# A change to a kernel

A Trainium2 kernel in raw Bass. Each change is traced through the code before it is run; then its result is given, and at the end why.

## The inputs

From the reference program:

~~~python
D_MODEL = 1024
BATCH = 1
SEQ = 1024
DEPTH = 1
CHUNK = 64
Q_BLOCK = 128
EPS = 1e-6
POOL_WIDTH = D_MODEL // 4
POOL_WINDOWS = (2, 4, 8, 16)
POOL_GROUPS = len(POOL_WINDOWS)
POOL_GROUP = POOL_WIDTH // POOL_GROUPS
GLA_WIDTH = D_MODEL // 4
GLA_HEADS = 4
GLA_HEAD_DIM = GLA_WIDTH // GLA_HEADS
GLA_GATE_RANK = 16
GLA_TAU = 16.0
FOX_WIDTH = D_MODEL - POOL_WIDTH - GLA_WIDTH
FOX_HEAD_DIM = 64
FOX_HEADS = FOX_WIDTH // FOX_HEAD_DIM
D_FF = ((-(-8 * D_MODEL // 3)) + 255) // 256 * 256
IN_SIZES = (POOL_WIDTH,
            GLA_WIDTH, GLA_WIDTH, GLA_WIDTH, GLA_WIDTH,
            GLA_GATE_RANK,
            FOX_WIDTH, FOX_WIDTH, FOX_WIDTH,
            FOX_HEADS)
IN_WIDTH = sum(IN_SIZES)
CTX_LEN = 256
GRID_W = 64
N_MIXERS = 3
N_ATTN = (DEPTH + 2) // N_MIXERS
N_FNET = (DEPTH + 1) // N_MIXERS
N_RWKV = DEPTH // N_MIXERS
NORM_EPS = 1e-6
DA_HEADS = 8
DA_HEAD_DIM = D_MODEL // DA_HEADS // 2
ROPE_BASE = 10000.0
SUBLN_EPS = 1e-5
FN_GROUPS = 8
def setup_inputs(seed=0):
    out = dict(first_inputs(seed))
    for name, value in second_inputs(seed + 1).items():
        if name != "x":
            out[name + "_2"] = value
    return out
def setup_inputs(seed=0):
    import zlib
    import numpy as np
    out = dict(_drawn_inputs(seed))
    spreads = {}
    factors = {'ln1': 3.414,
     'b_a': 3.943,
     'gla_gn': 8.0,
     'ln2': 4.226,
     'ln_f': 2.736,
     'ctx_2': 4.021,
     'c_ctx_2': 2.996,
     'norm_gain_2': 8.0,
     'ada_b_2': 3.912,
     'final_gain_2': 7.858,
     'da_lam_q_2': 8.0,
     'da_lam_k_2': 8.0,
     'da_subln_gain_2': 22.206}
    for name, (base, spread) in spreads.items():
        noise = np.random.default_rng([zlib.crc32(name.encode()), seed]).standard_normal(out[name].shape)
        drawn = base * np.exp(spread * noise) if base else spread * noise
        out[name] = jnp.asarray(drawn.astype(out[name].dtype))
    for name, factor in factors.items():
        out[name] = (out[name] * factor).astype(out[name].dtype)
    return out
~~~

## The kernel

This version passes the check below. Parts that the changes do not touch are left out, as marked.

~~~python
import math
from contextlib import ExitStack
import numpy as np
import concourse.bass as bass
from concourse import mybir
F32 = mybir.dt.float32
F32R = mybir.dt.float32r
U32 = mybir.dt.uint32
ACT = mybir.ActivationFunctionType
ALU = mybir.AluOpType
AX = mybir.AxisListType
P = 128
D = 1024
KT = D // P
SEQ = 1024
NT = SEQ // P
HALF = SEQ // 2
CTX = 256
NKEY = SEQ + CTX
NKT = NKEY // P
DH = 64
HEADS2 = 8
D_FF = 2816
FT = D_FF // P
CHUNK = 64
NCH = SEQ // CHUNK
# ... lines 27 to 34 left out
class Steps:
    def __init__(self, eng, sem, per=0, i=0):
        self.eng, self.sem, self.base, self.n, self.per = eng, sem, i * per, 0, per
# ... lines 38 to 41 left out
    def end(self):
        assert self.n == self.per, (self.n, self.per)
class Core:
    def __init__(self, nc, ctx, dram):
        self.nc, self.ctx, self.d, self.sems = nc, ctx, dram, []
        self.hh = self.sb("h_hi", [P, KT, SEQ], F32R)
        self.hl = self.sb("h_lo", [P, KT, SEQ], F32R)
        self.raw = self.sb("w_raw", [P, 2, D], F32)
        self.wh = self.sb("w_hi", [P, 2, D], F32R)
        self.wl = self.sb("w_lo", [P, 2, D], F32R)
        self.cols = self.sb("cols_sb", [P, NCOLS], F32)
        self.ident = self.sb("ident", [P, P], F32)
        self.mods = self.sb("mods", [P, 24, 2], F32)
        self.eps = self.sb("eps_col", [P, 2], F32)
        self.neglam = self.sb("neglam", [P, 1], F32)
        self.subg = self.sb("subg", [P, 1], F32)
        self.psum = ctx.enter_context(nc.psum_tensor("psum", [P, 8 * 512], F32))
        self.ps = [self.psum[:, i * 512:(i + 1) * 512] for i in range(8)]
    def sb(self, name, shape, dt):
        return self.ctx.enter_context(self.nc.sbuf_tensor(name, shape, dt))
    def sem(self, name):
        self.sems.append(self.nc.alloc_semaphore(name))
# ... lines 64 to 68 left out
class Phase:
    def __init__(self, core, name):
        self.core, self.name, self.stack = core, name, ExitStack()
# ... lines 72 to 76 left out
    def sb(self, name, shape, dt):
        return self.stack.enter_context(self.core.nc.sbuf_tensor(f"{self.name}_{name}", shape, dt))
    def sem(self, name):
        return self.core.sem(f"{self.name}_{name}")
class Weights:
    def __init__(self, ph, core, bufs, last, pieces):
        self.core, self.bufs, self.last, self.pieces = core, bufs, last, pieces
        self.loaded = [ph.sem(f"w_loaded{b}") for b in range(2)]
        self.hi = [ph.sem(f"w_hi{b}") for b in range(2)]
        self.lo = [ph.sem(f"w_lo{b}") for b in range(2)]
        self.piece_done = ph.sem("piece_done")
        self.uses = [max(bufs.count(b), 1) for b in range(2)]
    def nth(self, i, c):
        b = self.bufs[c]
        return i * self.uses[b] + self.bufs[:c].count(b)
    def load(self, sync, i, c, src):
        b = self.bufs[c]
        sync.wait_ge(self.lo[b], self.nth(i, c) + 1)
        sync.dma_start(self.core.raw[:, b, :], src).then_inc(self.loaded[b], 16)
    def round_hi(self, act, i, c):
        b = self.bufs[c]
        act.wait_ge(self.loaded[b], self.nth(i, c) * 16 + 16)
        before = [x for x in range(c) if self.bufs[x] == b]
        if before:
            act.wait_ge(self.piece_done, (i + 1) * self.pieces + self.last[before[-1]] + 1)
        else:
            final = [x for x in range(len(self.bufs)) if self.bufs[x] == b][-1]
            act.wait_ge(self.piece_done, i * self.pieces + self.last[final] + 1)
        act.activation(self.core.wh[:, b, :], self.core.raw[:, b, :], ACT.Copy).then_inc(self.hi[b], 1)
    def start_lo(self, pool):
        for b in range(2):
            pool.sem_inc(self.lo[b], 1)
    def subtract_lo(self, pool, i, c):
        b = self.bufs[c]
        pool.wait_ge(self.hi[b], self.nth(i, c) + 1)
        pool.tensor_tensor(self.core.wl[:, b, :], self.core.raw[:, b, :], self.core.wh[:, b, :].bitcast(F32),
                           ALU.subtract).then_inc(self.lo[b], 1)
    def start_pieces(self, pe):
        pe.sem_inc(self.piece_done, self.pieces)
# ... lines 116 to 130 stand in the diff
    def __init__(self, ph, core, y, hi, lo, groups, width, gain, bias=None):
        self.core, self.y, self.hi_t, self.lo_t = core, y, hi, lo
        self.groups, self.width, self.gain, self.bias = groups, width, gain, bias
        self.ready = ph.sem("y_ready")
        self.turned = ph.sem("h_turned")
        self.hi = ph.sem("h_hi")
        self.lo = ph.sem("h_lo")
        self.tmp_done = ph.sem("h_tmp")
        self.tmp = ph.sb("h_tmp", [P, 2, width * P], F32) if bias else None
    def pe(self, pe, g):
        pe.wait_ge(self.ready, g + 1)
        for k in range(KT):
            n = g * KT + k
            if n >= 4:
                pe.wait_ge(self.lo, n - 3)
            for t in range(self.width):
                last = pe.transpose(self.core.ps[n % 4][:, t * P:(t + 1) * P],
                                    self.y[:, g * self.width + t, k * P:(k + 1) * P], self.core.ident[:, :])
            last.then_inc(self.turned, 1)
    def act(self, act, g):
        w = self.width * P
        for k in range(KT):
            n = g * KT + k
            act.wait_ge(self.turned, n + 1)
            act.activation(self.hi_t[:, k, g * w:(g + 1) * w], self.core.ps[n % 4][:, 0:w], ACT.Identity,
                           scale=self.gain(k), bias=self.bias(k) if self.bias else 0.0).then_inc(self.hi, 1)
    def dve(self, dve, g):
        w = self.width * P
        for k in range(KT):
            n = g * KT + k
            dve.wait_ge(self.hi, n + 1)
            src, hi, lo = self.core.ps[n % 4][:, 0:w], self.hi_t[:, k, g * w:(g + 1) * w], self.lo_t[:, k, g * w:(g + 1) * w]
# ... lines 163 to 172 left out
def modulation(core):
    nc, d = core.nc, core.d
    with Phase(core, "mod") as ph:
# ... lines 176 to 181 left out
        with nc.Block() as block:
# ... lines 183 to 211 left out
            def _(dve):
# ... lines 213 to 228 left out
                for j in range(2):
                    last = dve.tensor_tensor(core.mods[:, :, j], core.mods[:, :, j], core.cols[:, C_ADA:C_ADA + 24], ALU.add)
                step(last)
                for j in range(2):
                    last = dve.scalar_tensor_tensor(core.mods[:, 8:16, j], core.mods[:, 8:16, j], 1.0,
                                                    core.cols[:, C_NG:C_NG + KT], ALU.add, ALU.mult)
                step(last)
def norm_of_input(core):
    nc, d = core.nc, core.d
    with Phase(core, "in") as ph:
        y = ph.sb("y", [P, NT, D], F32)
        sq = ph.sb("sq", [P, D], F32)
# ... lines 241 to 277 left out
def gates_and_pool(core, mix, la, tbase, rf):
    nc, d, ps = core.nc, core.d, core.ps
    with Phase(core, "gate") as ph:
# ... lines 281 to 290 left out
        ws = Weights(ph, core, [0, 1, 0], [1, 3, 5], 6)
        s_c, s_gaf, s_u, s_pool = ph.sem("consts"), ph.sem("gaf_copied"), ph.sem("u_copied"), ph.sem("pool_step")
# ... lines 293 to 295 left out
        with nc.Block() as block:
# ... lines 297 to 305 left out
            def _(act):
# ... lines 307 to 312 left out
                for n, (func, scale, bias) in enumerate(((ACT.Abs, 1.0, core.cols[32:40, C_BF:C_BF + 1]),
                                                         (ACT.Exp, -1.0, 0.0), (ACT.Ln, 1.0, 1.0))):
                    act.wait_ge(s_gaf, 2) if n == 0 else act.wait_ge(s_fact, n)
                    act.activation(fl[32:40, 0, :], gaf[32:40, :] if n == 0 else fl[32:40, 0, :], func,
                                   bias=bias, scale=scale).then_inc(s_fact, 1)
# ... lines 318 to 331 left out
                for n in range(4):
                    c, hf = n // 2, n % 2
                    act.wait_ge(s_pm, n + 1)
                    act.activation(mix[:, c, hf * HALF:(hf + 1) * HALF], ps[4 + n % 2][:, :], ACT.Copy,
                                   scale=core.cols[:, C_POOL + c:C_POOL + c + 1]).then_inc(s_pev, 1)
# ... lines 337 to 412 left out
    nc, d, ps = core.nc, core.d, core.ps
# ... lines 414 to 426 left out
        ob, sq = qi, qx
        reset = e
        state = lambda pr: chunks(la[:, pr, :])
        ws = Weights(ph, core, [0, 1] * 4, [2 * c + 1 for c in range(8)], 16)
        s_c, s_ev, s_att0 = ph.sem("consts"), ph.sem("copied"), ph.sem("att_zeroed")
# ... lines 432 to 435 left out
        chunks = lambda ap: ap.rearrange("p (n c) -> p n c", c=CHUNK)
# ... lines 437 to 601 left out
    nc, d, ps = core.nc, core.d, core.ps
# ... lines 603 to 606 left out
        v = [ph.sb(n, [P, NT, P], F32R) for n in ("v_hi", "v_lo")]
        vT = ph.sb("v_feat", [P, SEQ], F32)
# ... lines 609 to 611 left out
        pt = [ph.sb(n, [P, 2, HALF], F32R) for n in ("pt_hi", "pt_lo")]
# ... lines 613 to 618 left out
        ws = Weights(ph, core, [0, 1, 0], [1, 3, 5], 6)
# ... lines 620 to 699 left out
                dve.sem_inc(s["pt_lo"], 2)
# ... lines 701 to 757 left out
                pe.sem_inc(s["pt_turned"], 12)
                pe.sem_inc(s["pv_done"], 2)
# ... lines 760 to 793 left out
                    def turn(h, g, kt):
                        n = nth_pt(i, h, g, kt)
                        if kt == 0:
                            pe.wait_ge(s["scaled"], i * UNITS + h * 8 + 4 * g + 6)
                        pe.wait_ge(s["pt_lo"], n + 1)
                        for b in range(max(kt - 4 * g, 0), 4):
                            last = pe.transpose(ps[4 + kt % 2][:, b * P:(b + 1) * P],
                                                slot(4 * g + b)[:, kt * P:(kt + 1) * P], core.ident[:, :])
                        last.then_inc(s["pt_turned"], 1)
                    def times_v(h, g, kt):
                        n = nth_pt(i, h, g, kt)
                        c0 = max(kt - 4 * g, 0) * P
                        if kt == 0:
                            pe.wait_ge(s["o_read"], i * 4 + h * 2 + g + 1)
                        pe.wait_ge(s["pt_lo"], n + 3)
                        out, b = ps[6 + g][:, c0:HALF], kt % 2
                        pe.matmul(out, v[0][:, kt, :], pt[0][:, b, c0:HALF], start=(kt == 0), stop=False)
                        pe.matmul(out, v[0][:, kt, :], pt[1][:, b, c0:HALF], start=False, stop=False)
                        pe.matmul(out, v[1][:, kt, :], pt[0][:, b, c0:HALF], start=False, stop=(kt == nkt[g] - 1))\
                          .then_inc(s["pv_done"], 1)
# ... lines 814 to 829 left out
        self.core, self.feat, self.w_src = core, feat, w_src
        self.wh = ph.sb("w_all_hi", [P, KT, D], F32R)
        self.wl = ph.sb("w_all_lo", [P, KT, D], F32R)
# ... lines 833 to 857 left out
        ps, hh, hl = self.core.ps, self.core.hh, self.core.hl
# ... lines 859 to 880 left out
        sq = ph.sb("sq", [P, D], F32)
# ... lines 882 to 940 left out
    nc, d, ps = core.nc, core.d, core.ps
    with Phase(core, "gu") as ph:
        ws = Weights(ph, core, [0, 1], [1, 3], 4)
# ... lines 944 to 983 left out
def down(core, hid):
    nc, d = core.nc, core.d
    with Phase(core, "down") as ph:
# ... lines 987 to 1008 left out
        with nc.Block() as block:
            @block.sync
            def _(sync):
# ... lines 1012 to 1014 left out
                for g in range(2):
                    def body(i, first, last):
                        for b in range(2):
                            sync.wait_ge(wlo, g * FT + 2 * i + b + 1)
                            sync.dma_start(core.raw[:, b, :], d["w_down"][2 * i + b, :, :]).then_inc(loaded[b], 16)
# ... lines 1020 to 1029 left out
            def _(act):
                for g in range(2):
                    def body(i, first, last):
                        for b in range(2):
                            n = g * FT + 2 * i + b
                            act.wait_ge(loaded[b], (g * (FT // 2) + i) * 16 + 16)
                            act.wait_ge(mm, n + 1)
                            act.activation(core.wh[:, b, :], core.raw[:, b, :], ACT.Copy).then_inc(whi, 1)
                            act.activation(ah[b], hid[:, 2 * i + b, g * HALF:(g + 1) * HALF], ACT.Copy).then_inc(ahi, 1)
# ... lines 1039 to 1059 left out
            def _(pool):
                pool.sem_inc(wlo, 2)
                for g in range(2):
                    def body(i, first, last):
                        for b in range(2):
                            pool.wait_ge(whi, g * FT + 2 * i + b + 1)
                            pool.tensor_tensor(core.wl[:, b, :], core.raw[:, b, :], core.wh[:, b, :].bitcast(F32),
                                               ALU.subtract).then_inc(wlo, 1)
                    rounds(pool, g, body)
            @block.vector
            def _(dve):
                step = Steps(dve, s_step)
                for g in range(2):
                    def body(i, first, last):
                        for b in range(2):
                            dve.wait_ge(ahi, g * FT + 2 * i + b + 1)
                            dve.tensor_tensor(al[b], hid[:, 2 * i + b, g * HALF:(g + 1) * HALF], ah[b].bitcast(F32),
                                              ALU.subtract).then_inc(alo, 1)
# ... lines 1078 to 1104 left out
            def _(pe):
                pe.sem_inc(mm, 2)
                for g in range(2):
                    def body(i, first, last):
                        for b in range(2):
                            n = g * FT + 2 * i + b
                            pe.wait_ge(wlo, n + 3)
                            pe.wait_ge(alo, n + 1)
                            if g and first and b == 0:
                                pe.wait_ge(s_ss, 4)
                            for t in range(4):
                                for f, w, m in ((ah, core.wh, 0), (ah, core.wl, 1), (al, core.wh, 2)):
                                    for c in range(2):
                                        mmul = pe.matmul(core.ps[2 * t + c][:, :], f[b][:, t * P:(t + 1) * P],
                                                         w[:, b, c * 512:(c + 1) * 512],
                                                         start=(first and b == 0 and m == 0), stop=(last and b == 1 and m == 2))
                            mmul.then_inc(mm, 1)
# ... lines 1122 to 1125 left out
def context_norm(core, hc):
    nc, d = core.nc, core.d
    with Phase(core, "ctx") as ph:
        y = ph.sb("y", [P, 2, D], F32)
        sq = ph.sb("sq", [P, D], F32)
# ... lines 1131 to 1134 left out
        with nc.Block() as block:
            @block.sync
            def _(sync):
                sync.dma_start(y[:, :, :], d["ctx"].rearrange("t p n -> p t n")).then_inc(s_x, 16)
            @block.scalar
            def _(act):
                act.wait_ge(s_x, 16)
                for t in range(2):
                    act.activation(sq[:, :], y[:, t, :], ACT.Square, accum_out=ss[:, t:t + 1]).then_inc(s_ss, 1)
# ... lines 1144 to 1148 left out
            def _(dve):
                step = Steps(dve, s_step)
                dve.wait_ge(s_ss, 2)
                dve.tensor_scalar(ss[:, :], ss[:, :], 1.0 / D, EPS, ALU.mult, ALU.add).then_inc(s_ms, 1)
# ... lines 1153 to 1159 left out
            def _(pe):
                tr.pe(pe, 0)
def differential_attention(core, hc):
    nc, d, ps = core.nc, core.d, core.ps
# ... lines 1164 to 1169 stand in the diff
        v = [ph.sb(n, [P, NKT, P], F32R) for n in ("v_hi", "v_lo")]
        zs = ph.sb("silu_z", [P, SEQ], F32)
        pr = ph.sb("probs", [P, 8, NKEY], F32)
# ... lines 1173 to 1182 stand in the diff
        rr = ph.sb("recip", [P, 2, 2], F32)
# ... lines 1184 to 1238 stand in the diff
                        if z == 0:
# ... lines 1240 to 1295 stand in the diff
                dve.sem_inc(s["pt_lo"], 2)
# ... lines 1297 to 1323 stand in the diff
                                          negate=True).then_inc(s[f"max{z}"], 1)
                    def recips(qb):
                        u = i * 8 + qb
                        b = qb % 2
                        dve.wait_ge(s["prob0"], u + 2)
                        dve.wait_ge(s["prob1"], u + 2)
                        dve.reciprocal(rr[:, b, :], rs[:, b, :]).then_inc(s["rsum"], 1)
                        dve.wait_ge(s["rsum"], u + 1)
                        dve.tensor_tensor(nl[:, b:b + 1], rr[:, b, 1:2], core.neglam[:, :], ALU.mult).then_inc(s["nl"], 1)
                    def combine(qb):
                        u = i * 8 + qb
                        dve.wait_ge(s["p1"], u + 1)
                        dve.scalar_tensor_tensor(pr[:, qb, :], pr[:, qb, :], rr[:, qb % 2, 0:1], p1[:, :],
                                                 ALU.mult, ALU.add).then_inc(s["comb"], 1)
# ... lines 1338 to 1410 stand in the diff
                            out = core.psum[:, 1536 * z + a:1536 * z + a + n]
                            pe.matmul(out, q[0][r, c0], k[0][r, a:a + n], start=True, stop=False)
                            pe.matmul(out, q[0][r, c0], k[1][r, a:a + n], start=False, stop=False)
                            last = pe.matmul(out, q[1][r, c0], k[0][r, a:a + n], start=False, stop=True)
                        last.then_inc(s[f"score{z}"], 1)
                    def turn(n):
# ... lines 1417 to 1472 stand in the diff
        op = OutProjection(ph, core, feat, d["da_w_out"])
        x = ph.sb("x", [P, 2, D], F32)
        gt = ph.sb("gt_row", [P, D], F32)
        fg = ph.sb("final_gain", [P, D], F32)
        diag = ph.sb("gt_diag", [P, P], F32)
        ones = ph.sb("ones", [P, P], F32)
        ss = ph.sb("ss", [P, NT], F32)
        y = feat
        s_f = [ph.sem(f"feat{k}") for k in range(KT)]
# ... lines 1482 to 1485 left out
        with nc.Block() as block:
# ... lines 1487 to 1490 left out
            def _(pool):
                for k in range(KT):
                    pool.dma_start(feat[:, k, :], d["o_feat"][k, :, :]).then_inc(s_f[k], 16)
# ... lines 1494 to 1544 left out
def program(nc, d, upto="out"):
    with ExitStack() as ctx:
        core = Core(nc, ctx, d)
        modulation(core)
        norm_of_input(core)
        with ExitStack() as first:
            mix = first.enter_context(nc.sbuf_tensor("mix", [P, KT, SEQ], F32))
            with ExitStack() as gates:
                tbase = gates.enter_context(nc.sbuf_tensor("gate_rows", [P, SEQ], F32))
                rf = gates.enter_context(nc.sbuf_tensor("gate_rows_key", [P, SEQ], F32R))
                with ExitStack() as decays:
                    la = decays.enter_context(nc.sbuf_tensor("log_decay", [P, 2, SEQ], F32))
# ... lines 1557 to 1565 left out
        with ExitStack() as second:
            hc = [second.enter_context(nc.sbuf_tensor(n, [P, KT, CTX], F32R)) for n in ("hc_hi", "hc_lo")]
# ... lines 1568 to 1577 left out
def shape_constants():
# ... lines 1579 to 1595 left out
    rope = np.ascontiguousarray(np.stack([np.cos(ang), sign * np.sin(ang)], axis=1).astype(np.float32))
# ... lines 1597 to 1623 left out
    a["da_w_in"] = feature_tiles(np.concatenate([tile(m, j) for j in range(HEADS2) for m in da], axis=1))
# ... lines 1625 to 1650 left out
~~~

## The check

Each version is built for the chip and then run in the instruction-level simulator with its race detector on. The run must end, and the outputs must be finite and agree with the reference within bounds. A version can fail by a data race, a semaphore race, a deadlock, NaN or inf, wrong values, a read of memory that it has not written, or a refusal by the build. The simulator fills memory that was never written with NaN and refuses most reads of bytes that still belong to an earlier tile.

## Change 1, to the kernel above

~~~diff
--- before.py
+++ after.py
@@ -116,15 +116,18 @@
     def wait_tile(self, pe, i, c):
         b = self.bufs[c]
         pe.wait_ge(self.lo[b], self.nth(i, c) + 2)
+    def contract(self, pe, c, out, hi, lo, at, n, k):
+        b = self.bufs[c]
+        wh, wl = self.core.wh[:, b, k * P:(k + 1) * P], self.core.wl[:, b, k * P:(k + 1) * P]
+        rh, rl = hi[:, k, at:at + n], lo[:, k, at:at + n]
+        pe.matmul(out, wh, rh, start=(k == 0), stop=False)
+        pe.matmul(out, wh, rl, start=False, stop=False)
+        last = pe.matmul(out, wl, rh, start=False, stop=(k == KT - 1))
+        if k == KT - 1:
+            last.then_inc(self.piece_done, 1)
     def piece(self, pe, c, out, hi, lo, at, n):
-        b = self.bufs[c]
         for k in range(KT):
-            wh, wl = self.core.wh[:, b, k * P:(k + 1) * P], self.core.wl[:, b, k * P:(k + 1) * P]
-            rh, rl = hi[:, k, at:at + n], lo[:, k, at:at + n]
-            pe.matmul(out, wh, rh, start=(k == 0), stop=False)
-            pe.matmul(out, wh, rl, start=False, stop=False)
-            last = pe.matmul(out, wl, rh, start=False, stop=(k == KT - 1))
-        last.then_inc(self.piece_done, 1)
+            self.contract(pe, c, out, hi, lo, at, n, k)
     def done(self, i, p):
         return (i + 1) * self.pieces + p + 1
 class Transposes:
@@ -1164,6 +1167,15 @@
     STEPS = 2 * NKT
     PIECES = 10
     TILE = (0, 0, 1, 1, 1, 2, 2, 2, 3, 3)
+    BANK = (1, 2, 1, 2, 1, 2, 1, 2, 6, 7)
+    TURN_BANK, O_BANK, SS_BANK, VT_BANK = (6, 7), (0, 3), (4, 4), (6, 7, 5)
+    VT = ((2, 2), (0, 4), (1, 4))
+    cost = [(p, k, 0.5 if p in (4, 7) else 1.0) for p in range(8) for k in range(KT)]
+    share, spent, chunks = sum(c[2] for c in cost) / STEPS, 0.0, [[] for _ in range(STEPS)]
+    for p, k, c in cost:
+        chunks[min(int(spent / share), STEPS - 1)].append((p, k))
+        spent += c
+    end = [max(n for n in range(STEPS) if (p, KT - 1) in chunks[n]) for p in range(8)]
     with Phase(core, "diff") as ph:
         q = [ph.sb(n, [P, SEQ], F32R) for n in ("q_hi", "q_lo")]
         k = [ph.sb(n, [P, NKEY], F32R) for n in ("k_hi", "k_lo")]
@@ -1173,10 +1185,10 @@
         p1 = ph.sb("probs_1", [P, NKEY], F32)
         pt = [ph.sb(n, [P, 2, HALF], F32R) for n in ("pt_hi", "pt_lo")]
         rope = ph.sb("rope", [P, 2, SEQ], F32)
+        rc = ph.sb("rope_cos", [P, HALF], F32)
+        rsn = ph.sb("rope_sin", [P, HALF], F32)
         ob = ph.sb("o", [P, HALF], F32)
-        sq = ph.sb("sq", [P, HALF], F32)
         rt = ph.sb("rstd", [P, HALF], F32)
-        ot = ph.sb("o_out", [P, HALF], F32)
         ones = ph.sb("ones", [P, P], F32)
         nm = ph.sb("neg_max", [P, 2, 2], F32)
         rs = ph.sb("row_sum", [P, 2, 2], F32)
@@ -1184,55 +1196,118 @@
         nl = ph.sb("neg_lam_recip", [P, 2], F32)
         vT = p1
         ws = Weights(ph, core, [0, 1, 0, 1], [1, 4, 7, 9], PIECES)
-        names = ("consts qk_step qk_hi qk_done swapped act_read v_turned v_hi v_done score0 score1 max0 max1 prob0 prob1 "
-                 "rsum nl p1 comb pt_turned pt_hi pt_lo pv_done o_copied ss_done rstd o_step o_ready o_stored")
+        names = ("consts cos_term shuffled sin_term rotated qk_hi qk_done v_copied z_done v_turned v_hi v_done score0 score1 "
+                 "max0 max1 prob0 prob1 rsum nl p1 comb pt_turned pt_hi pt_lo pv_done o_copied ss_done ln rstd o_step o_ready "
+                 "o_stored")
         s = {n: ph.sem(n) for n in names.split()}
         swap = [(j + 16) % 32 for j in range(32)]
-        def bank_turn(n):
-            return 6 if n <= 6 or n % 2 == 0 else 2
+        def heads(eng, body):
+            with eng.Fori(0, HEADS2 - 1) as i:
+                body(i, True)
+            body(HEADS2 - 1, False)
         with nc.Block() as block:
             @block.sync
             def _(sync):
                 sync.sem_inc(s["o_stored"], 16)
                 sync.dma_start(rope[:, :, :], d["rope"]).then_inc(s["consts"], 16)
-                with sync.Fori(0, HEADS2) as i:
-                    for c in range(4):
-                        ws.load(sync, i, c, d["da_w_in"][4 * i + c, :, :])
-                    for g in range(2):
-                        sync.wait_ge(s["o_ready"], 2 * i + g + 1)
-                        sync.dma_start(d["o_feat"][i, :, g * HALF:(g + 1) * HALF], ot[:, :]).then_inc(s["o_stored"], 16)
+                load = lambda h, c: ws.load(sync, h, c, d["da_w_in"][4 * h + c, :, :])
+                for c in range(4):
+                    load(0, c)
+                def body(i, more):
+                    if more:
+                        for c in range(3):
+                            load(i + 1, c)
+                    sync.wait_ge(s["o_ready"], 2 * i + 1)
+                    sync.dma_start(d["o_feat"][i, :, 0:HALF], rt[:, :]).then_inc(s["o_stored"], 16)
+                    if more:
+                        load(i + 1, 3)
+                    sync.wait_ge(s["o_ready"], 2 * i + 2)
+                    sync.dma_start(d["o_feat"][i, :, HALF:SEQ], rt[:, :]).then_inc(s["o_stored"], 16)
+                heads(sync, body)
                 sync.wait_ge(s["o_stored"], 16 * (2 * HEADS2 + 1))
             @block.gpsimd
             def _(pool):
+                def sine_term(h, j):
+                    o = slice((j % 2) * HALF, (j % 2 + 1) * HALF)
+                    pool.wait_ge(s["shuffled"], 4 * h + j + 1)
+                    pool.tensor_tensor(rsn[:, :], rsn[:, :], rope[:, 1, o], ALU.mult).then_inc(s["sin_term"], 1)
                 ws.start_lo(pool)
-                with pool.Fori(0, HEADS2) as i:
-                    for c in range(4):
-                        ws.subtract_lo(pool, i, c)
+                pool.wait_ge(s["consts"], 16)
+                for c in range(3):
+                    ws.subtract_lo(pool, 0, c)
+                    if c < 2:
+                        sine_term(0, 2 * c)
+                        sine_term(0, 2 * c + 1)
+                def body(i, more):
                     for qb in range(8):
+                        if qb == 0:
+                            ws.subtract_lo(pool, i, 3)
+                        if qb == 7 and more:
+                            ws.subtract_lo(pool, i + 1, 0)
                         pool.wait_ge(s["nl"], i * 8 + qb + 1)
                         pool.nop(nofuse=True)
                         pool.tensor_scalar(p1[:, :], p1[:, :], nl[:, qb % 2:qb % 2 + 1], 1.0, ALU.mult, ALU.mult)\
                             .then_inc(s["p1"], 1)
+                    if more:
+                        ws.subtract_lo(pool, i + 1, 1)
+                        for j in range(4):
+                            if j == 3:
+                                ws.subtract_lo(pool, i + 1, 2)
+                            sine_term(i + 1, j)
+                heads(pool, body)
             @block.scalar
             def _(act):
                 act.sem_inc(s["prob0"], 1)
                 act.sem_inc(s["prob1"], 1)
-                act.sem_inc(s["act_read"], 5)
-                with act.Fori(0, HEADS2) as i:
-                    def qk_hi(j):
-                        if j < 4:
-                            act.wait_ge(s["qk_step"], 12 * i + 3 * j + 3)
-                            src = sq[:, :]
-                        else:
-                            act.wait_ge(ws.piece_done, ws.done(i, 4))
-                            src = ps[6][:, 0:CTX]
-                        dst = q[0][:, j * HALF:(j + 1) * HALF] if j < 2 else k[0][:, (j - 2) * HALF:min((j - 1) * HALF, NKEY)]
-                        act.activation(dst, src, ACT.Copy, scale=DH ** -0.5 if j < 2 else 1.0).then_inc(s["qk_hi"], 1)
+                act.sem_inc(s["z_done"], 2)
+                def qk_hi(h, j):
+                    if j < 4:
+                        act.wait_ge(s["rotated"], 4 * h + j + 1)
+                        src = rc[:, :]
+                    else:
+                        act.wait_ge(ws.piece_done, ws.done(h, 4))
+                        src = ps[BANK[4]][:, 0:CTX]
+                    dst = q[0][:, j * HALF:(j + 1) * HALF] if j < 2 else k[0][:, (j - 2) * HALF:min((j - 1) * HALF, NKEY)]
+                    act.activation(dst, src, ACT.Copy, scale=DH ** -0.5 if j < 2 else 1.0).then_inc(s["qk_hi"], 1)
+                def v_copy(h, j):
+                    n = CTX if j == 2 else HALF
+                    act.wait_ge(ws.piece_done, ws.done(h, 5 + j))
+                    if j == 0:
+                        act.wait_ge(s["comb"], h * 8 + 1)
+                    act.activation(vT[:, j * HALF:j * HALF + n], ps[BANK[5 + j]][:, 0:n], ACT.Copy).then_inc(s["v_copied"], 1)
+                def v_hi(h, j):
+                    b, n = VT[j]
+                    act.wait_ge(s["v_turned"], 3 * h + j + 1)
+                    act.activation(v[0][:, 4 * b:4 * b + n, :], ps[VT_BANK[b]][:, 0:n * P].rearrange("p (t m) -> p t m", t=n),
+                                   ACT.Copy).then_inc(s["v_hi"], 1)
+                def next_head(h, n):
+                    for p in range(4):
+                        if n == end[p] + 2:
+                            qk_hi(h, p)
+                    for p in range(4, 8):
+                        if n == end[p]:
+                            qk_hi(h, 4) if p == 4 else v_copy(h, p - 5)
+                    if n == 0:
+                        ws.round_hi(act, h, 1)
+                    if n == 9:
+                        ws.round_hi(act, h, 2)
+                ws.round_hi(act, 0, 0)
+                ws.round_hi(act, 0, 1)
+                qk_hi(0, 0)
+                qk_hi(0, 1)
+                ws.round_hi(act, 0, 2)
+                for j in range(2, 5):
+                    qk_hi(0, j)
+                for j in range(3):
+                    v_copy(0, j)
+                for j in range(3):
+                    v_hi(0, j)
+                def body(i, more):
                     def hi(n):
                         b = n % 2
                         act.wait_ge(s["pt_turned"], STEPS * (i + 1) + n + 1)
                         act.wait_ge(s["pv_done"], STEPS * i + n + 1)
-                        act.activation(pt[0][:, b, :], ps[bank_turn(n)][:, :], ACT.Copy).then_inc(s["pt_hi"], 1)
+                        act.activation(pt[0][:, b, :], ps[TURN_BANK[b]][:, :], ACT.Copy).then_inc(s["pt_hi"], 1)
                     def prob(qb, z):
                         u = i * 8 + qb
                         act.wait_ge(s[f"max{z}"], u + 1)
@@ -1240,56 +1315,52 @@
                             act.wait_ge(s["pt_turned"], STEPS * i + NKT * (qb // 4) + NKT)
                         else:
                             act.wait_ge(s["comb"], u + 1)
+                            if qb == 0:
+                                act.wait_ge(s["v_turned"], 3 * i + 3)
                         dst = pr[:, qb, :] if z == 0 else p1[:, :]
                         act.activation(dst, core.psum[:, 1536 * z:1536 * z + NKEY], ACT.Exp, bias=nm[:, qb % 2, z:z + 1],
                                        accum_out=rs[:, qb % 2, z:z + 1]).then_inc(s[f"prob{z}"], 1)
+                    def silu_z(j):
+                        act.wait_ge(ws.piece_done, ws.done(i, 8 + j))
+                        act.activation(zs[:, j * HALF:(j + 1) * HALF], ps[BANK[8 + j]][:, :], ACT.Silu).then_inc(s["z_done"], 1)
                     def outputs(g):
-                        bank = (7, 4)[g]
                         act.wait_ge(s["pv_done"], STEPS * i + NKT * (g + 1) + 2)
                         act.wait_ge(s["o_step"], 2 * i + g + 1)
-                        act.activation(ob[:, :], ps[bank][:, :], ACT.Copy).then_inc(s["o_copied"], 1)
-                        act.activation(sq[:, :], ps[bank][:, :], ACT.Square).then_inc(s["o_copied"], 1)
+                        act.activation(ob[:, :], ps[O_BANK[g]][:, :], ACT.Copy).then_inc(s["o_copied"], 1)
+                        act.wait_ge(s["o_stored"], 16 * (2 * i + g) + 16)
+                        act.activation(rt[:, :], ps[O_BANK[g]][:, :], ACT.Square).then_inc(s["o_copied"], 1)
                     def rstd(g):
                         act.wait_ge(s["ss_done"], 2 * i + g + 1)
-                        act.activation(rt[:, :], ps[(3, 5)[g]][:, :], ACT.Ln, scale=1.0 / P, bias=core.eps[:, 1:2])\
-                           .then_inc(s["rstd"], 1)
-                        act.wait_ge(s["rstd"], 2 * (2 * i + g) + 1)
+                        act.activation(rt[:, :], ps[SS_BANK[g]][:, :], ACT.Ln, scale=1.0 / P, bias=core.eps[:, 1:2])\
+                           .then_inc(s["ln"], 1)
+                        act.wait_ge(s["ln"], 2 * i + g + 1)
                         act.activation(rt[:, :], rt[:, :], ACT.Exp, scale=-0.5).then_inc(s["rstd"], 1)
-                    ws.round_hi(act, i, 0)
-                    ws.round_hi(act, i, 1)
-                    qk_hi(0)
-                    qk_hi(1)
-                    ws.round_hi(act, i, 2)
-                    for j in range(2, 5):
-                        qk_hi(j)
                     ws.round_hi(act, i, 3)
-                    act.wait_ge(s["comb"], i * 8 + 1)
-                    for j, n in ((0, HALF), (1, HALF), (2, CTX)):
-                        act.wait_ge(ws.piece_done, ws.done(i, 5 + j))
-                        act.activation(vT[:, j * HALF:j * HALF + n], ps[6 + (5 + j) % 2][:, 0:n], ACT.Copy)\
-                           .then_inc(s["act_read"], 1)
-                    for j, n in ((0, 4), (1, 4), (2, 2)):
-                        act.wait_ge(s["v_turned"], 3 * i + j + 1)
-                        act.activation(v[0][:, 4 * j:4 * j + n, :], ps[j][:, 0:n * P].rearrange("p (t m) -> p t m", t=n),
-                                       ACT.Copy).then_inc(s["v_hi"], 1)
-                    for j in range(2):
-                        act.wait_ge(ws.piece_done, ws.done(i, 8 + j))
-                        act.activation(zs[:, j * HALF:(j + 1) * HALF], ps[6 + j][:, :], ACT.Silu).then_inc(s["act_read"], 1)
                     for qb in range(8):
                         prob(qb, 0)
-                        if qb > 4:
-                            hi(2 * (qb - 4) - 1)
                         prob(qb, 1)
-                        if qb >= 4:
-                            hi(2 * (qb - 4))
-                    for n in range(7, STEPS):
-                        hi(n)
+                        if qb == 6 and more:
+                            ws.round_hi(act, i + 1, 0)
+                    silu_z(0)
+                    silu_z(1)
+                    hi(0)
+                    for n in range(STEPS):
+                        if n + 1 < STEPS:
+                            hi(n + 1)
+                        if more:
+                            next_head(i + 1, n)
                         if n == 10:
                             outputs(0)
                         if n == 13:
                             rstd(0)
                     outputs(1)
+                    if more:
+                        v_hi(i + 1, 0)
+                        v_hi(i + 1, 1)
                     rstd(1)
+                    if more:
+                        v_hi(i + 1, 2)
+                heads(act, body)
             @block.vector
             def _(dve):
                 dve.sem_inc(s["comb"], 1)
@@ -1297,27 +1368,47 @@
                 dve.sem_inc(s["o_step"], 1)
                 dve.memset(ones[:, :], 1.0)
                 dve.wait_ge(s["consts"], 16)
-                with dve.Fori(0, HEADS2) as i:
-                    def rotate(j):
-                        o = slice((j % 2) * HALF, (j % 2 + 1) * HALF)
-                        dve.wait_ge(ws.piece_done, ws.done(i, j))
-                        if j:
-                            dve.wait_ge(s["qk_done"], 5 * i + j)
-                        dve.tensor_tensor(sq[:, :], ps[6 + j % 2][:, :], rope[:, 0, o], ALU.mult).then_inc(s["swapped"], 1)
-                        dve.stream_shuffle(ob[:, :], ps[6 + j % 2][:, :], swap).then_inc(s["qk_step"], 1)
-                        dve.wait_ge(s["qk_step"], 12 * i + 3 * j + 1)
-                        dve.tensor_tensor(ob[:, :], ob[:, :], rope[:, 1, o], ALU.mult).then_inc(s["qk_step"], 1)
-                        dve.wait_ge(s["qk_step"], 12 * i + 3 * j + 2)
-                        dve.wait_ge(s["swapped"], 4 * i + j + 1)
-                        dve.tensor_tensor(sq[:, :], sq[:, :], ob[:, :], ALU.add).then_inc(s["qk_step"], 1)
-                        dve.wait_ge(s["qk_step"], 12 * i + 3 * j + 3)
-                    def qk_lo(j):
-                        src = sq[:, :] if j < 4 else ps[6][:, 0:CTX]
-                        x = q if j < 2 else k
-                        o = slice(j * HALF, (j + 1) * HALF) if j < 2 else slice((j - 2) * HALF, min((j - 1) * HALF, NKEY))
-                        dve.wait_ge(s["qk_hi"], 5 * i + j + 1)
-                        dve.scalar_tensor_tensor(x[1][:, o], src, DH ** -0.5 if j < 2 else 1.0, x[0][:, o].bitcast(F32),
-                                                 ALU.mult, ALU.subtract).then_inc(s["qk_done"], 1)
+                def terms(h, j):
+                    o = slice((j % 2) * HALF, (j % 2 + 1) * HALF)
+                    dve.wait_ge(ws.piece_done, ws.done(h, j))
+                    if j:
+                        dve.wait_ge(s["qk_done"], 5 * h + j)
+                    dve.tensor_tensor(rc[:, :], ps[BANK[j]][:, :], rope[:, 0, o], ALU.mult).then_inc(s["cos_term"], 1)
+                    dve.stream_shuffle(rsn[:, :], ps[BANK[j]][:, :], swap).then_inc(s["shuffled"], 1)
+                def rotated(h, j):
+                    dve.wait_ge(s["cos_term"], 4 * h + j + 1)
+                    dve.wait_ge(s["sin_term"], 4 * h + j + 1)
+                    dve.tensor_tensor(rc[:, :], rc[:, :], rsn[:, :], ALU.add).then_inc(s["rotated"], 1)
+                def qk_lo(h, j):
+                    src = rc[:, :] if j < 4 else ps[BANK[4]][:, 0:CTX]
+                    x = q if j < 2 else k
+                    o = slice(j * HALF, (j + 1) * HALF) if j < 2 else slice((j - 2) * HALF, min((j - 1) * HALF, NKEY))
+                    dve.wait_ge(s["qk_hi"], 5 * h + j + 1)
+                    dve.scalar_tensor_tensor(x[1][:, o], src, DH ** -0.5 if j < 2 else 1.0, x[0][:, o].bitcast(F32),
+                                             ALU.mult, ALU.subtract).then_inc(s["qk_done"], 1)
+                def v_lo(h, j):
+                    b, n = VT[j]
+                    dve.wait_ge(s["v_hi"], 3 * h + j + 1)
+                    dve.tensor_tensor(v[1][:, 4 * b:4 * b + n, :], ps[VT_BANK[b]][:, 0:n * P].rearrange("p (t m) -> p t m", t=n),
+                                      v[0][:, 4 * b:4 * b + n, :].bitcast(F32), ALU.subtract).then_inc(s["v_done"], 1)
+                def next_head(h, n):
+                    for p in range(4):
+                        if n == end[p] + 2:
+                            qk_lo(h, p)
+                        if n == end[p] + 1:
+                            rotated(h, p)
+                        if n == end[p]:
+                            terms(h, p)
+                    if n == end[4]:
+                        qk_lo(h, 4)
+                for j in range(4):
+                    terms(0, j)
+                    rotated(0, j)
+                    qk_lo(0, j)
+                qk_lo(0, 4)
+                for j in range(3):
+                    v_lo(0, j)
+                def body(i, more):
                     def maxes(qb, z):
                         dve.wait_ge(s[f"score{z}"], i * 8 + qb + 1)
                         dve.tensor_reduce(nm[:, qb % 2, z:z + 1], core.psum[:, 1536 * z:1536 * z + NKEY], AX.X, ALU.max,
@@ -1338,73 +1429,83 @@
                     def lo(n):
                         b = n % 2
                         dve.wait_ge(s["pt_hi"], STEPS * i + n + 1)
-                        dve.tensor_tensor(pt[1][:, b, :], ps[bank_turn(n)][:, :], pt[0][:, b, :].bitcast(F32), ALU.subtract)\
+                        dve.tensor_tensor(pt[1][:, b, :], ps[TURN_BANK[b]][:, :], pt[0][:, b, :].bitcast(F32), ALU.subtract)\
                            .then_inc(s["pt_lo"], 1)
                     def gated(g):
                         c = 2 * i + g
-                        dve.wait_ge(s["rstd"], 2 * c + 2)
-                        dve.wait_ge(s["o_stored"], 16 * c + 16)
-                        dve.scalar_tensor_tensor(ot[:, :], ob[:, :], core.subg[:, 0:1], rt[:, :], ALU.mult, ALU.mult)\
+                        dve.wait_ge(s["rstd"], c + 1)
+                        dve.wait_ge(s["z_done"], 2 * i + 4)
+                        dve.scalar_tensor_tensor(rt[:, :], ob[:, :], core.subg[:, 0:1], rt[:, :], ALU.mult, ALU.mult)\
                            .then_inc(s["o_step"], 1)
                         dve.wait_ge(s["o_step"], c + 2)
-                        dve.tensor_tensor(ot[:, :], ot[:, :], zs[:, g * HALF:(g + 1) * HALF], ALU.mult).then_inc(s["o_ready"], 1)
-                    for j in range(4):
-                        rotate(j)
-                        qk_lo(j)
-                    qk_lo(4)
-                    for j, n in ((0, 4), (1, 4), (2, 2)):
-                        dve.wait_ge(s["v_hi"], 3 * i + j + 1)
-                        dve.tensor_tensor(v[1][:, 4 * j:4 * j + n, :], ps[j][:, 0:n * P].rearrange("p (t m) -> p t m", t=n),
-                                          v[0][:, 4 * j:4 * j + n, :].bitcast(F32), ALU.subtract).then_inc(s["v_done"], 1)
+                        dve.tensor_tensor(rt[:, :], rt[:, :], zs[:, g * HALF:(g + 1) * HALF], ALU.mult).then_inc(s["o_ready"], 1)
                     for qb in range(8):
                         maxes(qb, 0)
-                        if qb > 4:
-                            lo(2 * (qb - 4) - 1)
                         if qb:
                             recips(qb - 1)
                         maxes(qb, 1)
                         if qb:
                             combine(qb - 1)
-                        if qb >= 4:
-                            lo(2 * (qb - 4))
                     recips(7)
-                    lo(7)
+                    lo(0)
                     combine(7)
-                    for n in range(8, STEPS):
-                        lo(n)
+                    for n in range(STEPS):
+                        if n + 1 < STEPS:
+                            lo(n + 1)
+                        if more:
+                            next_head(i + 1, n)
                         if n == 14:
                             gated(0)
+                    if more:
+                        v_lo(i + 1, 0)
+                        v_lo(i + 1, 1)
                     gated(1)
+                    if more:
+                        v_lo(i + 1, 2)
+                heads(dve, body)
             @block.tensor
             def _(pe):
                 ws.start_pieces(pe)
                 pe.sem_inc(s["pt_turned"], STEPS)
                 pe.sem_inc(s["pv_done"], 2)
-                with pe.Fori(0, HEADS2) as i:
-                    def piece(p):
-                        c = TILE[p]
+                def contract(h, p, k):
+                    c, ctx = TILE[p], p in (4, 7)
+                    if k == 0:
                         if p == 0 or TILE[p - 1] != c:
-                            ws.wait_tile(pe, i, c)
-                        if p == 0:
-                            pe.wait_ge(s["act_read"], 5 * i + 4)
-                            pe.wait_ge(s["pt_lo"], STEPS * i + 2)
-                        elif p == 1:
-                            pe.wait_ge(s["act_read"], 5 * i + 5)
-                            if_outputs_read(i)
+                            ws.wait_tile(pe, h, c)
+                        if p == 0 or p == 1:
+                            pe.wait_ge(s["prob0"], h * 8 + 1)
                         elif p < 7:
-                            pe.wait_ge(s["qk_done"], 5 * i + p - 1)
-                        else:
-                            pe.wait_ge(s["act_read"], 5 * i + p - 1)
-                        ctx = p in (4, 7)
-                        first = TILE.index(c)
-                        n = CTX if ctx else HALF
-                        hi, lo = (hc[0], hc[1]) if ctx else (core.hh, core.hl)
-                        ws.piece(pe, c, ps[6 + p % 2][:, 0:n], hi, lo, 0 if ctx else (p - first) * HALF, n)
-                    def if_outputs_read(i):
-                        pe.wait_ge(s["pv_done"], STEPS * i + 2)
+                            pe.wait_ge(s["qk_done" if p == 6 else "shuffled"], 5 * h + 5 if p == 6 else 4 * h + p - 1)
+                        elif p == 7:
+                            pe.wait_ge(s["v_copied"], 3 * h + 1)
+                        elif p == 8:
+                            pe.wait_ge(s["v_done"], 3 * h + 3)
+                    n = CTX if ctx else HALF
+                    at = 0 if ctx else (p - TILE.index(c)) * HALF
+                    hi, lo = (hc[0], hc[1]) if ctx else (core.hh, core.hl)
+                    ws.contract(pe, c, ps[BANK[p]][:, 0:n], hi, lo, at, n, k)
+                def turn_v(h):
+                    for j, (b, n) in enumerate(VT):
+                        pe.wait_ge(s["v_copied"], 3 * h + 3)
+                        for t in range(n):
+                            at = (4 * b + t) * P
+                            last = pe.transpose(ps[VT_BANK[b]][:, t * P:(t + 1) * P], vT[:, at:at + P], core.ident[:, :])
+                        last.then_inc(s["v_turned"], 1)
+                for p in range(8):
+                    for kk in range(KT):
+                        contract(0, p, kk)
+                turn_v(0)
+                def body(i, more):
                     def score(qb, z):
                         u = i * 8 + qb
                         pe.wait_ge(s[f"prob{z}"], u + 1)
+                        if qb == 0 and z == 0:
+                            pe.wait_ge(s["qk_done"], 5 * i + 5)
+                            pe.wait_ge(s["v_copied"], 3 * i + 3)
+                        if qb == 0 and z == 1:
+                            pe.wait_ge(s["v_done"], 3 * i + 1)
+                            pe.wait_ge(s["ln"], 2 * i)
                         r, c0 = slice(z * DH, (z + 1) * DH), slice(qb * P, (qb + 1) * P)
                         for a in range(0, NKEY, HALF):
                             n = min(HALF, NKEY - a)
@@ -1417,56 +1518,44 @@
                         g, kt = n // NKT, n % NKT
                         if kt == 0:
                             pe.wait_ge(s["comb"], i * 8 + 4 * g + 5)
-                        if n == 7:
-                            pe.wait_ge(s["prob0"], i * 8 + 9)
-                        pe.wait_ge(s["pt_lo"], STEPS * i + n + (2 if n <= 6 else 1))
+                        if n < 2:
+                            pe.wait_ge(s["z_done"], 2 * i + 3 + n)
+                        pe.wait_ge(s["pt_lo"], STEPS * i + n + 1)
                         for b in range(4):
-                            last = pe.transpose(ps[bank_turn(n)][:, b * P:(b + 1) * P],
+                            last = pe.transpose(ps[TURN_BANK[n % 2]][:, b * P:(b + 1) * P],
                                                 pr[:, 4 * g + b, kt * P:(kt + 1) * P], core.ident[:, :])
                         last.then_inc(s["pt_turned"], 1)
                     def times_v(n):
                         g, kt, b = n // NKT, n % NKT, n % 2
-                        if n == NKT:
-                            pe.wait_ge(s["prob1"], i * 8 + 9)
+                        if kt == 0:
+                            pe.wait_ge(s[f"prob{g}"], i * 8 + 9)
                         pe.wait_ge(s["pt_lo"], STEPS * i + n + 3)
-                        out = ps[(7, 4)[g]][:, :]
+                        out = ps[O_BANK[g]][:, :]
                         pe.matmul(out, v[0][:, kt, :], pt[0][:, b, :], start=(kt == 0), stop=False)
                         pe.matmul(out, v[0][:, kt, :], pt[1][:, b, :], start=False, stop=False)
                         pe.matmul(out, v[1][:, kt, :], pt[0][:, b, :], start=False, stop=(kt == NKT - 1))\
                           .then_inc(s["pv_done"], 1)
                     def squares(g):
                         pe.wait_ge(s["o_copied"], 2 * (2 * i + g) + 2)
-                        pe.matmul(ps[(3, 5)[g]][:, :], ones[:, :], sq[:, :], start=True, stop=True)\
+                        pe.matmul(ps[SS_BANK[g]][:, :], ones[:, :], rt[:, :], start=True, stop=True)\
                           .then_inc(s["ss_done"], 1)
-                    for p in range(8):
-                        piece(p)
-                    for j, n in ((0, 4), (1, 4), (2, 2)):
-                        pe.wait_ge(s["act_read"], 5 * i + 5 + j + 1)
-                        for t in range(n):
-                            at = (4 * j + t) * P
-                            last = pe.transpose(ps[j][:, t * P:(t + 1) * P], vT[:, at:at + P], core.ident[:, :])
-                        last.then_inc(s["v_turned"], 1)
-                    for p in (8, 9):
-                        piece(p)
-                    pe.wait_ge(s["qk_done"], 5 * i + 5)
-                    pe.wait_ge(s["v_done"], 3 * i + 3)
-                    for qb in range(8):
-                        score(qb, 0)
-                        if qb > 4:
-                            times_v(2 * (qb - 4) - 2)
-                            turn(2 * (qb - 4) - 1)
-                        score(qb, 1)
-                        if qb > 4:
-                            times_v(2 * (qb - 4) - 1)
-                        if qb >= 4:
-                            turn(2 * (qb - 4))
-                    for n in range(6, STEPS):
+                    for slot in range(16):
+                        score(slot // 2, slot % 2)
+                        contract(i, 8 + slot // KT, slot % KT)
+                    turn(0)
+                    for n in range(STEPS):
                         if n + 1 < STEPS:
                             turn(n + 1)
                         times_v(n)
+                        if more:
+                            for p, kk in chunks[n]:
+                                contract(i + 1, p, kk)
                         if n == 11:
                             squares(0)
+                    if more:
+                        turn_v(i + 1)
                     squares(1)
+                heads(pe, body)
 def block_output(core, feat):
     nc, d, ps = core.nc, core.d, core.ps
     with Phase(core, "out") as ph:
~~~

### Trace

1. Hunks in order.
- `Weights.piece` is split into `contract(…, k)`. `piece_done` now fires at k = 7.
- Constants: `BANK`, `TURN_BANK`, `O_BANK`, `SS_BANK`, `VT_BANK`, `VT`, and a compile-time `chunks`/`end` schedule.
- Buffers: `rc` and `rsn` replace `sq` and `ot`. `rt` now holds the squares, the rstd and the output.
- Semaphores are renamed and split: `cos_term`, `shuffled`, `sin_term`, `rotated`, `v_copied`, `z_done`, `ln`.
- `heads` peels head 7.
- Sync loads one head ahead.
- Pool takes the sine product.
- ACT, DVE and PE prepare head i+1 inside the PV loop of head i; pieces 8 and 9 sit between scores.

2. The schedule. Total cost is 6·8 + 2·4 = 56, so the share is 2.8. The last k of each piece has spent 7, 15, 23, 31, 35.5, 43, 51, 55.5 before it, which gives `end` = [2, 5, 8, 11, 12, 15, 18, 19]. Piece 5 begins at 36 (n = 12), piece 6 at 44 (n = 15), piece 7 at 52 (n = 18). The loop's `k` is rebound to the tile list afterwards, and `contract` has its own parameter `k`. Names are sound. SBUF: two [P, HALF] F32 out, two in, net zero.

3. `piece_done`: 10 at start, 18 after the prologue, 20 after pieces 8 and 9 of head 0, then 21 for piece 0 of head 1. `done(1,0)` = 2·10+1 = 21. The counts hold.

4. Is order inverted at n = 12? ACT runs `qk_hi(h,4)` at n = 12 and `qk_hi(h,3)` only at n = 13. DVE at n = 12 runs `rotated(h,3)`, then `qk_lo(h,4)`, which waits for `qk_hi` ≥ 5h+5. After ACT's n = 12 the count is 5h+4, so DVE stalls. ACT at n = 13 first runs `hi(14)`: it needs turn 14 and `pv_done` from times_v(12). Turn 14 needs `pt_lo` ≥ 20i+15, that is lo(0..12); DVE issued lo(13) before stalling. PE's chunk 12 begins piece 5, needing `shuffled` 4h+4 (terms(3), DVE n = 11) and tile 2. Then `qk_hi(3)` needs `rotated` 4h+4, already issued. The count reaches 5h+5 and DVE goes on. No cycle. The late release also means both hi parts are written before either lo, so the swapped counts mislead nobody; piece 6 waits for `qk_done` 5h+5, both.

5. Rope buffers. terms(j) writes `rc` after `qk_done` 5h+j, at n = 5, 8, 11, after qk_lo at n = 4, 7, 10. ACT's read of `rc` precedes that qk_lo through `qk_hi`. `rsn`: shuffle, then pool after `shuffled`, then the add after `sin_term` and `cos_term`. terms(0) has no wait, but for ACT's read of `rc` qk_lo(3) of the previous head, on DVE, had seen ACT's count. Every producer and consumer is tied.

6. Banks 1 and 2. Scores z=0 use banks 0–2, z=1 banks 3–5. Pieces 0 and 1 wait for `prob0` 8(i+1)+1, all eight exponentials. Pieces 2, 3, 4, 5 wait for `shuffled` 4h+1..4h+4, the shuffle reading piece p−2. Is the cosine read of that bank also finished? It sits just before the shuffle on DVE, whose queue the Trainium skill's PSUM page calls strict FIFO, with a pipeline flush after each operation; the shuffle's completion covers it. Piece 6 in bank 1 waits for both readers of piece 4. Piece 7 in bank 2 waits for `v_copied` 3h+1, the copy of piece 5. The next z=0 score waits for `v_copied` 3i+3.

7. Banks 0, 3, 4, 5. times_v(0) waits for `prob0` 8i+9, times_v(10) for `prob1` 8i+9. outputs(0) and outputs(1) read banks 0 and 3; PE's `squares` waits for `o_copied` before the next head's scores. squares(1) into bank 4 follows outputs(1), which ACT issues after Ln of group 0. Score z=1 waits for `ln` 2i and for `v_done` 3i+1, the bank 5 readers, since `VT[0]` is (2, 2).

8. Banks 6 and 7. turn_v overwrites them after times_v(19), whose wait `pt_lo` 20i+22 covers all twenty lo. Piece 8 waits for `v_done` 3h+3, which clears both banks. Turns 0 and 1 wait for `z_done` 2i+3 and 2i+4 after initial 2: the silu of that bank is done.

9. Weights. load(i+1,0) needs subtract(i,2); load(i+1,1) needs subtract(i,3), pool qb = 0; load(i+1,2) needs subtract(i+1,0), pool qb = 7, whose hi is rounded after prob(6,1) with `piece_done` ≥ done(i,7). round_hi(i+1,1) at n = 0 waits for piece 9. round_hi(i+1,2) at n = 9 waits for piece 1 of the new head (n = 5). Pool then runs subtract 1, sine 0–2, subtract 2, sine 3; piece 5 needs subtract 2 at n = 12, and sine 2 needed only terms(2) at n = 8. The sync stream stores group 0 after load(i+1,2), so nothing early is blocked.

10. Prologue. Pool: subtract 0, sine 0, sine 1, subtract 1. Sine 1 needs piece 1 (tile 0) and qk_lo(0); piece 2 then gets tile 1. round_hi(0,2) needs piece 1 and the reloaded raw. Sines 2 and 3 need pieces 2 and 3 on tile 1; piece 5 gets subtract 2. No circle.

11. `rt`. Square waits for `o_stored` 16(2i+g)+16 with 16 initial: the former store has landed, and one store is in flight at a time. Ln waits for `ss_done`, Exp for `ln`, DVE for `rstd`, the second product for `o_step`, the DMA for `o_ready`. `ob` is rewritten after `o_step` 2i+g+1. outputs(1) needs store(i,0), issued after gated(0) at n = 14, before PE's end.

12. `p1` as `vT`: v_copy(h,0) at n = 15 waits for `comb` 8h+1, combine(7). The next prob(0,1) waits for `v_turned` 3i+3. `zs` is rewritten by silu after ACT has seen maxima that DVE issued behind gated(1). `v` is overwritten only after turn_v, behind times_v(19). pr slot 7 is written by combine(7) before turn(10), which waits for `comb` 8i+9.

13. Legality: pool touches only `rsn`, `rope`, `p1` and weights, all SBUF. The lone new matmul operand `rt` is F32 like `ones`. The phase has four more named semaphores (33 against 29).

14. Nothing traced fails. The riskiest new access is the out-of-order pair `qk_hi(h,4)`/`qk_hi(h,3)`, closed by DVE's wait for 5h+5 with ACT free to reach it; next is `shuffled` releasing a bank also read by the cosine product, closed by DVE order. The forecast is a pass.

Verdict before the run: it passes the check (chance of passing: 82 in 100).

### Result

The version passed the check.

## Why change 1 passed

A near version deadlocked:

~~~text
DeadlockException: Deadlock detected!
simulate(): machine quiescent with 19 timeline(s) still parked — deadlock:
  Core 0: ACT waits for SP, SP waits for DVE, DVE waits for ACT.
  The program has branches, so an instruction said to be still to come may never run.
  Core 0: ACT is stuck at I-8706 (FusedRegOps, just before kernel.py:105): diff_w_loaded0 (Sem147) is 48 and must be >= 64. SP I-5325 (DMACopy, kernel.py:95) adds 16 on each pass of its loop, and SP is stuck in that loop at I-8690; 1 more i
~~~

From that version to this one:

~~~diff
--- before.py
+++ after.py
@@ -1212,15 +1212,14 @@
                 sync.dma_start(rope[:, :, :], d["rope"]).then_inc(s["consts"], 16)
                 load = lambda h, c: ws.load(sync, h, c, d["da_w_in"][4 * h + c, :, :])
-                for c in range(3):
+                for c in range(4):
                     load(0, c)
                 def body(i, more):
-                    load(i, 3)
                     if more:
-                        for c in range(2):
+                        for c in range(3):
                             load(i + 1, c)
                     sync.wait_ge(s["o_ready"], 2 * i + 1)
                     sync.dma_start(d["o_feat"][i, :, 0:HALF], rt[:, :]).then_inc(s["o_stored"], 16)
                     if more:
-                        load(i + 1, 2)
+                        load(i + 1, 3)
                     sync.wait_ge(s["o_ready"], 2 * i + 2)
                     sync.dma_start(d["o_feat"][i, :, HALF:SEQ], rt[:, :]).then_inc(s["o_stored"], 16)
~~~

The tightest place is the `sync` stream, which interleaves head i+1's weight loads with head i's output stores. ACT rounds tile 2 of the next head at n == 9, through `ws.round_hi(act, h, 2)`. The store of group 0 waits for `o_ready` 2i+1, which DVE gives only in `gated(0)` at n == 14. So the load of tile 2 must precede that wait, and `for c in range(3): load(i + 1, c)` puts it there.

The near version issued `load(i + 1, 2)` after `sync.wait_ge(s["o_ready"], 2 * i + 1)`. Its message fits i = 0: `diff_w_loaded0` is 48, the loads (0,0), (0,2) and (1,0). It must reach 64, which is nth(1,2)·16+16 = 3·16+16. SP very likely stood at the `o_ready` wait; DVE needed ACT's later `hi` steps to reach `gated(0)`; ACT needed the load. That is the printed ring ACT, SP, DVE.

`load(i + 1, 3)` may stay behind the first store, because its rounding opens the next body. The moved loads close no ring: `load(i + 1, 2)` waits for `subtract_lo(pool, i + 1, 0)` at qb == 7, before the PV loop. The deciding rule comes from the code and message: an in-order stream holds every later instruction behind its wait.

On a chip. No chip run of this version is shown, and a pass in the simulator leaves that open.

The trace in hindsight. The forecast was right. Step 9 decided it: it places `round_hi(i+1,2)` at n = 9 and the group 0 store after `load(i+1,2)`. It did not set n = 9 against `gated(0)` at n = 14, the gap the near version fell into, and step 14 ranked other places higher.

Step 5, "terms(0) has no wait", is false: it waits for `piece_done`; only the `qk_done` wait is absent. Step 13, "pool touches only `rsn`, `rope`, `p1` and weights", is false: Pool also reads `nl`, which is in SBUF too. Step 6 credits the pipeline flush to the PSUM page, which states only the strict FIFO; the flush stands on the VectorE page, which adds that it is not a data-visibility fence.

The pass settles, for the simulator, the swapped `qk_hi` order of step 4 and the allocation of 33 named semaphores against 29.

To carry over. When weight loads for the next iteration share one in-order queue with output stores, check that each load is issued before any wait whose producer lies, in the pipeline, after that load's first consumer.
